# A change to a kernel

A Trainium2 kernel in raw Bass. Each change is traced through the code before it is run; then its result is given, and at the end why.

## The inputs

From the reference program:

~~~python
D_MODEL = 1024
BATCH = 1
SEQ = 256
DEPTH = 1
RET_HEADS = 4
RET_QK_DIM = 64
RET_V_DIM = 128
RET_CHUNK = 128
RET_WIDTH = RET_HEADS * RET_V_DIM
MOBA_HEADS = 8
MOBA_HEAD_DIM = 64
MOBA_WIDTH = MOBA_HEADS * MOBA_HEAD_DIM
MOBA_BLOCK = 256
MOBA_TOPK = 3
MOBA_QBLOCK = 64
REL_BUCKETS = 32
REL_MAX_DIST = 128
D_FF = -(-8 * D_MODEL // (3 * 256)) * 256
MIX_WIDTH = RET_WIDTH + MOBA_WIDTH
IN_COLS = 2 * RET_HEADS * RET_QK_DIM + 2 * RET_WIDTH + 3 * MOBA_WIDTH
EPS = 1e-6
ROPE_BASE = 10000.0
kernel_name = "hybrid_retention_moba_sandwich_block"
_drawn_inputs = setup_inputs
def setup_inputs(seed: int = 0) -> dict:
    key = jax.random.key(seed)
    ks = jax.random.split(key, 12)
    f32 = jnp.float32
    def w(k, shape, fan_in):
        return jax.random.normal(k, shape, f32) * fan_in ** -0.5
    def gain(k):
        return 1.0 + 0.02 * jax.random.normal(k, (DEPTH, D_MODEL), f32)
    return {
        "x": jax.random.normal(ks[0], (BATCH, SEQ, D_MODEL), f32),
        "w_in": w(ks[1], (DEPTH, D_MODEL, IN_COLS), D_MODEL),
        "w_out": w(ks[2], (DEPTH, MIX_WIDTH, D_MODEL), MIX_WIDTH),
        "pre_mix_norm": gain(ks[3]),
        "post_mix_norm": gain(ks[4]),
        "pre_ffn_norm": gain(ks[5]),
        "post_ffn_norm": gain(ks[6]),
        "rel_bias": 0.5 * jax.random.normal(ks[7], (REL_BUCKETS, MOBA_HEADS), f32),
        "w_gate": w(ks[8], (DEPTH, D_MODEL, D_FF), D_MODEL),
        "w_up": w(ks[9], (DEPTH, D_MODEL, D_FF), D_MODEL),
        "w_down": w(ks[10], (DEPTH, D_FF, D_MODEL), D_FF),
    }
def setup_inputs(seed=0):
    import zlib
    import numpy as np
    out = dict(_drawn_inputs(seed))
    spreads = {}
    factors = {'post_mix_norm': 3.484, 'pre_ffn_norm': 3.235, 'post_ffn_norm': 4.753}
    for name, (base, spread) in spreads.items():
        noise = np.random.default_rng([zlib.crc32(name.encode()), seed]).standard_normal(out[name].shape)
        drawn = base * np.exp(spread * noise) if base else spread * noise
        out[name] = __import__('jax').numpy.asarray(drawn.astype(out[name].dtype))
    for name, factor in factors.items():
        out[name] = (out[name] * factor).astype(out[name].dtype)
    return out
~~~

## The kernel

This version passes the check below. Parts that the changes do not touch are left out, as marked.

~~~python
import math
from contextlib import ExitStack
import numpy as np
import concourse.bass as bass
from concourse import mybir
F32 = mybir.dt.float32
F32R = mybir.dt.float32r
ALU = mybir.AluOpType
ACT = mybir.ActivationFunctionType
AX_X = mybir.AxisListType.X
P = 128
D = 1024
S = 256
NT = S // P
NK = D // P
RH, RD, RV = 4, 64, 128
MH, MD = 8, 64
# ... lines 18 to 21 left out
BUCKETS, MAX_DIST = 32, 128
CW = 512
UNIT = 1024
# ... lines 25 to 27 left out
UPG = NK * CW // UNIT
KPU = UNIT // CW
# ... lines 30 to 37 left out
RAW = 6
RING = 8
DRING = 4
LEAD = 5
MASKED = 1e30
REV = 2 * P + S // 2
Q_T, K_T, S0, RQK_T = 5, 9, 10, 18
PT_LAG, PV_LAG = 2, 3
# ... lines 46 to 52 left out
def hybrid_layer(nc, xt, x, g_in, g_post_mix, g_pre_ffn, g_post_ffn, rel_bias,
                 w_in, w_out, w_gu, w_dn, ident_c, rope_c, decay_c, bucket_c, bias_row, out):
    with ExitStack() as ctx:
        def sb(name, shape, dt=F32, scope=ctx):
            return scope.enter_context(nc.sbuf_tensor(name, shape, dt))
        def sem(name):
            return ctx.enter_context(nc.semaphore(name))
        raw = sb("raw", [P, RAW, UNIT])
        w_hi = sb("w_hi", [P, RING, UNIT], F32R)
        w_lo = sb("w_lo", [P, RING, UNIT], F32R)
        a_hi = sb("a_hi", [P, NK, S], F32R)
# ... lines 64 to 66 left out
        xs = sb("xs", [P, NT, D])
        xg = sb("xg", [P, NT, D])
        gm = sb("gm", [P, D])
        gp = sb("gp", [P, D])
        gf = sb("gf", [P, D])
        junk = sb("junk", [P, CW])
        ident = sb("ident", [P, P])
        gin = sb("gin", [P, NK])
        ms = sb("ms", [P, 4, NT, 2])
        va = sb("va", [P, 4, NT])
# ... lines 77 to 82 stand in the diff
        with ExitStack() as attn:
            v = sb("v", [P, NT, CW], scope=attn)
            rv = sb("rv", [P, NT, CW], scope=attn)
            decay = sb("decay", [P, RH, 3 * P], scope=attn)
            rope = sb("rope", [P, NT, 3, RD // 2], scope=attn)
            lmin = sb("lmin", [P, NT, MH], scope=attn)
            esum = sb("esum", [P, NT, MH], scope=attn)
# ... lines 90 to 92 left out
            with ExitStack() as early:
                xT = sb("xT", [P, NK, S], scope=early)
                qn = sb("qn", [P, NT, CW], scope=early)
                kn = sb("kn", [P, NT, CW], scope=early)
                rel = sb("rel", [BUCKETS + 1, MH], scope=early)
                bucket = sb("bucket", [BUCKETS + 1, REV], scope=early)
                brow = sb("brow", [MH, REV], scope=early)
            with ExitStack() as late:
# ... lines 101 to 104 left out
                with ExitStack() as mid:
                    bias = sb("bias", [P, MH, S], scope=mid)
                    qT = sb("qT", [P, MB, S], scope=mid)
                    kT = sb("kT", [P, MB, S], scope=mid)
                    pr = sb("pr", [P, 3, 3 * P], scope=mid)
                    pT = sb("pT", [P, 2, 3 * P], scope=mid)
                with ExitStack() as tail:
                    mix = sb("mix", [P, NT, D], scope=tail)
                    ret = sb("ret", [P, NT, CW], scope=tail)
                    gate = sb("gate", [P, NT, CW], scope=tail)
        with ExitStack() as ffn:
            d_hi = sb("d_hi", [P, DRING, UNIT], F32R, scope=ffn)
            d_lo = sb("d_lo", [P, DRING, UNIT], F32R, scope=ffn)
            h_hi = sb("h_hi", [P, NT, DN, P], F32R, scope=ffn)
            h_lo = sb("h_lo", [P, NT, DN, P], F32R, scope=ffn)
            sil = sb("sil", [P, NT, FG], scope=ffn)
            hid = sb("hid", [P, NT, FG], scope=ffn)
            res = sb("res", [P, NT, D], scope=ffn)
        bank01 = ctx.enter_context(nc.psum_tensor("bank01", [P, 2, CW], F32))
        bank23 = ctx.enter_context(nc.psum_tensor("bank23", [P, 2, CW], F32))
        bank45 = ctx.enter_context(nc.psum_tensor("bank45", [P, 2, CW], F32))
        bank67 = ctx.enter_context(nc.psum_tensor("bank67", [P, 2, CW], F32))
        pj = [bank01, bank23]
        wk = bank45
        po = bank67
        ro = bank01
        pm = [bank67, bank23]
        ph = bank45
        pg = bank01
# ... lines 134 to 146 stand in the diff
        ident_loaded = sem("ident_loaded")
        rope_loaded = sem("rope_loaded")
        decay_loaded = sem("decay_loaded")
        rel_loaded = sem("rel_loaded")
        rel_one = sem("rel_one")
        brow_done = sem("brow_done")
# ... lines 153 to 160 left out
        half_ready = sem("half_ready")
# ... lines 162 to 177 left out
        l_ready = sem("l_ready")
        p_ready = sem("p_ready")
# ... lines 180 to 192 left out
        xg_ready = sem("xg_ready")
        hg_ready = sem("hg_ready")
# ... lines 195 to 200 stand in the diff
        hid_ready = [sem(f"hid_ready{t}") for t in range(NT)]
        h_turned = [sem(f"h_turned{t}") for t in range(NT)]
        hhi_ready = [sem(f"hhi_ready{t}") for t in range(NT)]
        hlo_ready = [sem(f"hlo_ready{t}") for t in range(NT)]
# ... lines 205 to 211 stand in the diff
        def dn_n(g, j):
            if isinstance(g, int) and g == NF - 1:
# ... lines 214 to 216 left out
        def wait_raw(eng, n, rounds=0):
            eng.wait_ge(raw_loaded[n % RAW], 16 * rounds + 16 * (n // RAW + 1))
        def wait_factor(eng, what, t):
            eng.wait_ge(rstd_ready, FACTORS.index((what, t)) + 1)
        def wait_projection(eng, group, t):
            if t == 0:
                eng.wait_ge(proj_done, group + 1)
            else:
                eng.wait_ge(w_used, UPG * (group + 1))
        def wait_mixer(eng, t, c):
            if (t, c) == (1, 1):
                eng.wait_ge(w_used, N_IN + N_OUT)
            else:
                eng.wait_ge(wm_done, 2 * t + c + 1)
# ... lines 231 to 242 left out
        def _(sp):
            def load(n, slot, src):
# ... lines 245 to 252 stand in the diff
            for s in range(GU):
                load(base + s, (base + s) % RAW, w_gu[s])
            def group(g, n0):
                for s in range(GU):
                    load(gu_n(g, s), (n0 + s) % RAW, w_gu[GU * g + s])
                for j in range(DN):
                    load(dn_n(g - 1, j), (n0 + GU + j) % RAW, w_dn[DN * (g - 1) + j])
            group(1, gu_n(1, 0))
            group(2, gu_n(2, 0))
            with sp.Fori(3, NF - 1, 2) as g:
                group(g, gu_n(3, 0))
                group(g + 1, gu_n(4, 0))
# ... lines 265 to 272 stand in the diff
        @block.gpsimd
        def _(pool):
            def factor(i):
                what, t = FACTORS[i]
                src = rms4[:, t, :] if what == RET_ else va[:, what, t:t + 1]
                dst = rs4[:, t, :] if what == RET_ else rstd[:, what, t:t + 1]
                pool.wait_ge(var_ready, i + 1)
                pool.tensor_tensor(dst, src, half[:, 0:src.shape[1]], ALU.pow).then_inc(rstd_ready, 1)
            pool.memset(rel[BUCKETS:BUCKETS + 1, :], 1.0).then_inc(rel_one, 1)
            pool.wait_ge(rel_one, 1)
            pool.memset(half[:, :], -0.5).then_inc(half_ready, 1)
# ... lines 284 to 312 stand in the diff
                wait_raw(act, n)
                if n >= RING:
                    act.wait_ge(w_used, n - RING + 1)
                act.activation(w_hi[:, n % RING, :], raw[:, n % RAW, :], ACT.Copy).then_inc(hi_ready, 1)
            squared = [0]
            def squares(what, t, c, src):
                if squared[0]:
                    act.wait_ge(sq_done, squared[0])
# ... lines 321 to 345 stand in the diff
                    act.activation(dst[:, t, :], pj[group % 2][:, t, :], ACT.Copy,
                                   scale=scale(t)).then_inc(done, 1)
            def turned_out(dst, src, turned, done, order=lambda ap: ap):
                for t in range(NT):
                    act.wait_ge(turned, t + 1)
                    act.activation(dst[:, :, t * P:(t + 1) * P],
                                   order(src[:, t, :].rearrange("p (b i) -> p b i", i=P)), ACT.Copy
                                   ).then_inc(done, 1)
# ... lines 354 to 359 stand in the diff
                    wait_factor(act, X_, NT - 1)
                    rows_out(qn, 0, lambda t: nq[:, t:t + 1], q_nat)
                if u == Q_T + 1:
                    turned_out(qT, wk, q_turned, qT_ready, order=backwards)
                if u == 2 * UPG:
                    rows_out(kn, 1, r_x, k_nat)
                if u == K_T + 1:
# ... lines 367 to 379 stand in the diff
                    rows_out(rv, 4, r_x, rv_nat)
                if u == MIX_T + 1:
# ... lines 382 to 386 left out
                    act.wait_ge(ro_done, RH)
# ... lines 388 to 390 left out
            for t in range(NT):
                wait_projection(act, NG - 1, t)
                act.activation(gate[:, t, :], pj[1][:, t, :], ACT.Silu, scale=r_x(t)).then_inc(gate_ready, 1)
            for n in range(N_IN + LEAD, N_IN + N_OUT):
                hi_in(n)
            for t, b in ((0, 1), (1, 0)):
                act.wait_ge(mix_turned, NT + t + 1)
                act.activation(m_hi[:, 0:4, t * P:(t + 1) * P],
                               wk[:, b, :].rearrange("p (b i) -> p b i", i=P), ACT.Copy
# ... lines 400 to 421 stand in the diff
                a0 = N_IN + N_OUT + GU * g0 + s
                act.wait_ge(w_used, N_IN + N_OUT + GU * g + s - RING + 1)
                act.activation(w_hi[:, a0 % RING, :], raw[:, n0 % RAW, :], ACT.Copy).then_inc(hi_ready, 1)
            def hi_dn(g, j, g0):
                n0 = dn_n(g0, j)
                wait_raw(act, n0, g - g0)
                if not (isinstance(g, int) and DN * g + j < DRING):
                    act.wait_ge(d_used, DN * g + j - DRING + 1)
                act.activation(d_hi[:, (DN * g0 + j) % DRING, :], raw[:, n0 % RAW, :], ACT.Copy
                               ).then_inc(hi_ready, 1)
            def silu(g, t):
                wait_gate_up(act, g, t)
                if not (isinstance(g, int) and g == 0):
                    act.wait_ge(hid_ready[t], g)
                act.activation(sil[:, t, :], pg[:, t, 0:FG], ACT.Silu, scale=rstd[:, X1_, t:t + 1]
                               ).then_inc(sil_ready[t], 1)
            def h_hi_part(g, t):
                act.wait_ge(h_turned[t], g + 1)
                if not (isinstance(g, int) and g == 0):
                    wait_down(act, g - 1, t)
                act.activation(h_hi[:, t, :, :], pt[:, t, 0:FG].rearrange("p (b i) -> p b i", i=P),
                               ACT.Copy).then_inc(hhi_ready[t], 1)
            def group(g, g0, more=True):
# ... lines 445 to 464 stand in the diff
                group(g + 1, 3)
            group(NF - 1, NF - 1, more=False)
            h_hi_part(NF - 1, 1)
# ... lines 468 to 472 left out
        def _(dve):
            steps = [0]
            def small(ins):
                steps[0] += 1
                ins.then_inc(stat, 1)
                dve.wait_ge(stat, steps[0])
            def lo_in(n):
                dve.wait_ge(hi_ready, n + 1)
                dve.tensor_tensor(w_lo[:, n % RING, :], raw[:, n % RAW, :],
                                  w_hi[:, n % RING, :].bitcast(F32), ALU.subtract).then_inc(lo_ready, 1)
            def factor(what, t, squared):
                dve.wait_ge(sq_done, squared)
                dve.tensor_scalar(va[:, what, t:t + 1], ms[:, what, t, 0:1], ms[:, what, t, 1:2], EPS,
                                  ALU.add, ALU.add).then_inc(var_ready, 1)
            dve.wait_ge(gin_loaded, 16)
            for i in range(NK // KPU):
                dve.wait_ge(xt_loaded[i], 16)
                for k in range(KPU * i, KPU * (i + 1)):
                    dve.wait_ge(x_hi, k + 1)
# ... lines 492 to 498 stand in the diff
            wait_factor(dve, X_, NT - 1)
            dve.tensor_scalar(nq[:, :], rstd[:, X_, :], -1.0 / math.sqrt(MD), None, ALU.mult
                              ).then_inc(nq_ready, 1)
            def rotary(t):
                half = RD // 2
                r = rstd[:, X_, t:t + 1]
                src = pj[1][:, t, :].rearrange("p (n d) -> p n d", d=half)
                halves = pj[1][:, t, :].rearrange("p (n a d) -> p n a d", a=2, d=half)
                turned = rot_b[:, :].rearrange("p (n a d) -> p n a d", a=2, d=half)
                def table(i, n):
                    return rope[:, t, i:i + 1, :].broadcast_to([P, n, half])
                wait_projection(dve, 3, t)
                dve.scalar_tensor_tensor(out=rot[:, t, :].rearrange("p (n d) -> p n d", d=half), in0=src,
                                         scalar=r, in1=table(0, 4 * RH), op0=ALU.mult, op1=ALU.mult)
                dve.scalar_tensor_tensor(out=turned[:, :, 0, :], in0=halves[:, :, 1, :], scalar=r,
                                         in1=table(2, 2 * RH), op0=ALU.mult, op1=ALU.mult)
                small(dve.scalar_tensor_tensor(out=turned[:, :, 1, :], in0=halves[:, :, 0, :], scalar=r,
                                               in1=table(1, 2 * RH), op0=ALU.mult, op1=ALU.mult))
                dve.tensor_tensor(rot[:, t, :], rot[:, t, :], rot_b[:, :], ALU.add).then_inc(rot_ready, 1)
                dve.wait_ge(rot_ready, t + 1)
            def logits(h):
# ... lines 520 to 522 left out
                for t, (a, b) in enumerate([(0, P), (P, 3 * P)]):
                    ins = dve.tensor_tensor_reduce(out=pr[:, h % 3, a:b], in0=wk[:, 0, a:b],
                                                   in1=bias[:, h, P - t * P:S], scale=1.0,
                                                   scalar=3.0e38, op0=ALU.add, op1=ALU.min,
# ... lines 527 to 538 stand in the diff
                    logits(u - (S0 + 1))
                if 0 <= u - (S0 + PT_LAG + 1) < MH:
                    h = u - (S0 + PT_LAG + 1)
                    dve.wait_ge(pt_done, h + 1)
# ... lines 543 to 548 stand in the diff
                    dve.wait_ge(rs_done, h + 1)
                    dve.tensor_tensor(rs[:, h, :], wk[:, RS_BANK[h], 0:3 * P], decay[:, h, :], ALU.mult
                                      ).then_inc(rs_ready, 1)
                if u == S0 + PV_LAG + MH:
                    dve.wait_ge(p_ready, NT * MH)
                    small(dve.reciprocal(erec[:, :, :], esum[:, :, :]))
                    dve.wait_ge(pv_done, MH)
                    for t in range(NT):
                        dve.tensor_tensor(mix[:, t, CW:D].rearrange("p (h e) -> p h e", e=MD),
# ... lines 558 to 563 stand in the diff
                        dve.tensor_tensor(m_lo[:, 4:8, t * P:(t + 1) * P],
                                          backwards(wk[:, b, :].rearrange("p (b i) -> p b i", i=P)),
                                          m_hi[:, 4:8, t * P:(t + 1) * P].bitcast(F32), ALU.subtract
# ... lines 567 to 574 left out
                    for t in range(NT):
                        wait_factor(dve, RET_, t)
                        dve.tensor_tensor(ret[:, t, :].rearrange("p (h e) -> p h e", e=RV),
                                          ro[:, t, :].rearrange("p (h e) -> p h e", e=RV),
                                          rs4[:, t, :].unsqueeze(2).broadcast_to([P, RH, RV]),
                                          ALU.mult).then_inc(ret_ready, 1)
# ... lines 581 to 587 left out
            for t, b in ((0, 1), (1, 0)):
                dve.wait_ge(mhi_ready, NT + t + 1)
                dve.tensor_tensor(m_lo[:, 0:4, t * P:(t + 1) * P],
                                  wk[:, b, :].rearrange("p (b i) -> p b i", i=P),
                                  m_hi[:, 0:4, t * P:(t + 1) * P].bitcast(F32), ALU.subtract
                                  ).then_inc(mlo_ready, 1)
# ... lines 594 to 600 stand in the diff
                for c in range(2):
                    cols = slice(c * CW, (c + 1) * CW)
                    small(dve.scalar_tensor_tensor(out=mix[:, t, cols], in0=pm[t][:, c, :],
# ... lines 604 to 607 left out
            def a_lo_part(t, c):
                dve.wait_ge(ahi_ready, 2 * t + c + 1)
                dve.tensor_tensor(a_lo[:, 4 * c:4 * c + 4, t * P:(t + 1) * P],
                                  ph[:, c, :].rearrange("p (b i) -> p b i", i=P),
# ... lines 612 to 634 stand in the diff
                dve.wait_ge(hi_ready, gu_n(g, s) + 1)
                dve.tensor_tensor(w_lo[:, slot, :], raw[:, n0 % RAW, :], w_hi[:, slot, :].bitcast(F32),
                                  ALU.subtract).then_inc(lo_ready, 1)
            def lo_dn(g, j, g0):
                n0 = dn_n(g0, j)
                slot = (DN * g0 + j) % DRING
                dve.wait_ge(hi_ready, dn_n(g, j) + 1)
                dve.tensor_tensor(d_lo[:, slot, :], raw[:, n0 % RAW, :], d_hi[:, slot, :].bitcast(F32),
                                  ALU.subtract).then_inc(lo_ready, 1)
            def hidden(g, t):
                dve.wait_ge(sil_ready[t], g + 1)
                if not (isinstance(g, int) and g == 0):
                    dve.wait_ge(h_turned[t], g)
                dve.scalar_tensor_tensor(out=hid[:, t, :], in0=pg[:, t, FG:2 * FG],
                                         scalar=rstd[:, X1_, t:t + 1], in1=sil[:, t, :],
                                         op0=ALU.mult, op1=ALU.mult).then_inc(hid_ready[t], 1)
            def h_lo_part(g, t):
                dve.wait_ge(hhi_ready[t], g + 1)
                dve.tensor_tensor(h_lo[:, t, :, :], pt[:, t, 0:FG].rearrange("p (b i) -> p b i", i=P),
                                  h_hi[:, t, :, :].bitcast(F32), ALU.subtract).then_inc(hlo_ready[t], 1)
            def group(g, g0, more=True):
                if more:
# ... lines 657 to 671 stand in the diff
                group(g + 1, 3)
            group(NF - 1, NF - 1, more=False)
# ... lines 674 to 689 stand in the diff
                pe.matmul(acc, hi, wh, start=first, stop=False)
                pe.matmul(acc, hi, wl, start=False, stop=False)
# ... lines 692 to 694 left out
            def turn(dst, src, blocks, done):
                for b in range(blocks):
                    ins = pe.transpose(dst[:, b * P:(b + 1) * P], src[:, b * P:(b + 1) * P], ident[:, :])
# ... lines 698 to 709 stand in the diff
                            pe.wait_ge(q_nat, t + 1)
                        if g == 3:
# ... lines 712 to 715 left out
                            pe.wait_ge(rT_ready, t + 1)
                    for i in range(KPU):
# ... lines 718 to 723 stand in the diff
                                      first=(k == 0), last=(k == NK - 1))
# ... lines 725 to 730 stand in the diff
                    for t in range(NT):
                        pe.wait_ge(q_nat, t + 1)
                        turn(wk[:, t, :], qn[:, t, :], MB, q_turned)
# ... lines 734 to 738 left out
                if 0 <= u - S0 < MH:
# ... lines 740 to 743 left out
                    else:
                        pe.wait_ge(l_ready, h)
# ... lines 746 to 749 left out
                if 0 <= u - (S0 + PT_LAG) < MH:
                    h = u - (S0 + PT_LAG)
                    pe.wait_ge(p_ready, NT * (h + 1))
# ... lines 753 to 755 left out
                if 0 <= u - (S0 + PV_LAG) < MH:
                    h = u - (S0 + PV_LAG)
                    cols = slice(h * MD, (h + 1) * MD)
# ... lines 759 to 769 left out
                for h in RS_SLOT.get(u, []):
                    rows, b = head_rows(h), h // 2
                    if h == 0:
                        pe.wait_ge(rT_ready, NT)
                        pe.wait_ge(l_ready, MH)
                    elif h == 2:
                        pe.wait_ge(pT_ready, MH)
# ... lines 777 to 782 left out
                for h in RPV_SLOT.get(u, []):
                    cols = slice(h * RV, (h + 1) * RV)
# ... lines 785 to 791 left out
                if u == MIX_T:
                    for t, b in ((0, 1), (1, 0)):
# ... lines 794 to 800 stand in the diff
                        pe.wait_ge(lo_ready, n + 1)
                    ins = product(pm[t][:, c, :], m_hi[:, k, tile(t)], m_lo[:, k, tile(t)],
                                  w_hi[:, n % RING, c * CW:(c + 1) * CW],
                                  w_lo[:, n % RING, c * CW:(c + 1) * CW],
# ... lines 805 to 810 stand in the diff
                if t == 1:
# ... lines 812 to 818 left out
            for c in range(2):
                mixer(0, 1, c).then_inc(wm_done, 1)
            pe.wait_ge(mlo_ready, 2 * NT)
            def turn_scaled(t, c):
                pe.wait_ge(hg_ready, 2 * t + c + 1)
                if t == 1:
# ... lines 825 to 832 stand in the diff
                    pe.wait_ge(hid_ready[t], g)
                for s in range(GU):
                    a0 = N_IN + N_OUT + GU * g0 + s
                    if t == 0:
                        pe.wait_ge(lo_ready, (gu_n(g, s) if g0 else N_IN + N_OUT + s) + 1)
# ... lines 838 to 856 left out
            def down(g, t, g0, last=False):
                pe.wait_ge(hlo_ready[t], g + 1)
                if g0 == 0:
                    pe.wait_ge(x1_ready, t + 1)
                for c in range(2):
                    for j in range(DN):
                        slot = (DN * g0 + j) % DRING
                        if t == 0 and c == 0:
                            pe.wait_ge(lo_ready, dn_n(g, j) + 1)
# ... lines 866 to 875 left out
            def group(g, g0):
                gate_up(g, 0, g0)
                turn_hidden(g - 1, 1)
                down(g - 1, 0, g0 - 1)
                gate_up(g, 1, g0)
                turn_hidden(g, 0)
                down(g - 1, 1, g0 - 1)
# ... lines 883 to 901 left out
def _constants():
    ident = np.eye(P, dtype=np.float32)
    half = RD // 2
    inv = np.float32(10000.0) ** (-np.arange(half, dtype=np.float32) / np.float32(half))
    ang = (np.arange(S, dtype=np.float32)[:, None] * inv[None, :]).astype(np.float32).astype(np.float64)
    rope = np.stack([np.cos(ang), np.sin(ang), -np.sin(ang)], 1).astype(np.float32)
    rope = np.ascontiguousarray(rope.reshape(NT, P, 3, half).transpose(1, 0, 2, 3))
# ... lines 909 to 911 left out
    decay = np.where(dist >= 0, np.exp(np.maximum(dist, 0)[None] * log_gamma[:, None, None]), 0.0) * RD ** -0.5
    decay = np.ascontiguousarray(decay.transpose(1, 0, 2)).astype(np.float32)
    n = S - 1 - np.arange(REV)
    bucket = np.zeros((BUCKETS + 1, REV), np.float32)
    past = n >= 0
    bucket[_bucket(np.maximum(n, 0))[past], np.arange(REV)[past]] = -1.0
# ... lines 918 to 951 left out
~~~

## The check

Each version is built for the chip and then run in the instruction-level simulator with its race detector on. The run must end, and the outputs must be finite and agree with the reference within bounds. A version can fail by a data race, a semaphore race, a deadlock, NaN or inf, wrong values, a read of memory that it has not written, or a refusal by the build. The simulator fills memory that was never written with NaN and refuses most reads of bytes that still belong to an earlier tile. The race detector takes semaphore waits and drains, with what follows from them, as order. Queue order serves between TensorE's matmuls and transposes, except in the row-tile case below; on another engine it does not order a compute instruction's write after an earlier compute instruction's read, whatever the distance. It also counts as data races, when nothing orders them, two engines on one PSUM bank and 32-partition quadrant, reads included; two matmuls from different row tiles of one tiling mode into one bank and quadrant; and two Pool instructions in which different Q7 cores both read or both write the same 16 partitions, the cores being counted from each operand's start partition. A wait on an engine's compute instruction covers its earlier compute instructions. Most reads of SBUF or PSUM bytes last written under another tensor's name are refused, padding included.

## Change 1, to the kernel above

~~~diff
--- before.py
+++ after.py
@@ -77,6 +77,7 @@
         rstd = sb("rstd", [P, 4, NT])
         nq = sb("nq", [P, NT])
         half = sb("half", [P, RH])
+        warm = sb("warm", [P, RH])
         X_, MIX_, X1_, F_ = range(4)
         RET_ = 4
         FACTORS = [(what, t) for what in (X_, RET_, MIX_, X1_, F_) for t in range(NT)]
@@ -134,13 +135,16 @@
         pt = bank45
         pf = [bank67, bank23]
         raw_loaded = [sem(f"raw_loaded{i}") for i in range(RAW)]
+        warmed = sem("warmed")
+        hi_half = sem("hi_half")
+        lo_half = sem("lo_half")
         hi_ready = sem("hi_ready")
         lo_ready = sem("lo_ready")
         w_used = sem("w_used")
         d_used = sem("d_used")
         xt_loaded = [sem(f"xt_loaded{i}") for i in range(NK // KPU)]
         gin_loaded = sem("gin_loaded")
-        x_loaded = sem("x_loaded")
+        x_loaded = [sem(f"x_loaded{t}") for t in range(NT)]
         gm_loaded = sem("gm_loaded")
         gp_loaded = sem("gp_loaded")
         gf_loaded = sem("gf_loaded")
@@ -195,6 +199,7 @@
         hg_turned = sem("hg_turned")
         ahi_ready = sem("ahi_ready")
         alo_ready = sem("alo_ready")
+        mixn_ready = sem("mixn_ready")
         x1_ready = sem("x1_ready")
         gu_done = sem("gu_done")
         sil_ready = [sem(f"sil_ready{t}") for t in range(NT)]
@@ -205,7 +210,8 @@
         dn_done = sem("dn_done")
         f_done = sem("f_done")
         res_part = sem("res_part")
-        res_ready = sem("res_ready")
+        res_left = sem("res_left")
+        res_right = sem("res_right")
         out_stored = sem("out_stored")
         def gu_n(g, s):
             return N_IN + N_OUT + GU + PER * (g - 1) + s
@@ -245,8 +251,26 @@
                 if not (isinstance(n, int) and n < RAW):
                     sp.wait_ge(lo_ready, n - RAW + 1)
                 sp.dma_start(raw[:, slot, :], src).then_inc(raw_loaded[slot], 16)
+            sp.dma_start(gin[:, :], g_in).then_inc(gin_loaded, 16)
             for n in range(N_IN):
+                if n < NK // KPU:
+                    sp.dma_start(xT[:, KPU * n:KPU * (n + 1), :], xt[:, KPU * n:KPU * (n + 1), :]
+                                 ).then_inc(xt_loaded[n], 16)
+                if 4 <= n < 4 + NT:
+                    sp.dma_start(xs[:, n - 4, :], x[(n - 4) * P:(n - 3) * P, :]).then_inc(x_loaded[n - 4], 16)
+                if n == 6:
+                    sp.dma_start(ident[:, :], ident_c).then_inc(ident_loaded, 16)
                 load(n, n % RAW, w_in[n])
+                if n == 10:
+                    sp.dma_start(rope[:, :, :, :], rope_c).then_inc(rope_loaded, 16)
+                if n == 12:
+                    sp.dma_start(decay[:, :, :], decay_c).then_inc(decay_loaded, 16)
+                if n == 14:
+                    sp.dma_start(gp[:, :], g_pre_ffn.broadcast_to([P, D])).then_inc(gp_loaded, 16)
+                if n == 16:
+                    sp.dma_start(gm[:, :], g_post_mix.broadcast_to([P, D])).then_inc(gm_loaded, 16)
+                if n == 18:
+                    sp.dma_start(gf[:, :], g_post_ffn.broadcast_to([P, D])).then_inc(gf_loaded, 16)
             for i in range(N_OUT):
                 load(N_IN + i, (N_IN + i) % RAW, w_out[i])
             base = N_IN + N_OUT
@@ -265,8 +289,8 @@
             for j in range(DN):
                 load(dn_n(NF - 1, j), dn_n(NF - 1, j) % RAW, w_dn[DN * (NF - 1) + j])
             for t in range(NT):
-                for c in range(2):
-                    sp.wait_ge(res_ready, 2 * t + c + 1)
+                for c, ready in ((0, res_left), (1, res_right)):
+                    sp.wait_ge(ready, t + 1)
                     sp.dma_start(out[t * P:(t + 1) * P, c * CW:(c + 1) * CW],
                                  res[:, t, c * CW:(c + 1) * CW]).then_inc(out_stored, 16)
             sp.wait_ge(out_stored, 16 * 2 * NT)
@@ -284,29 +308,32 @@
             pool.wait_ge(half_ready, 1)
             pool.dma_start(rel[0:BUCKETS, :], rel_bias).then_inc(rel_loaded, 16)
             pool.dma_start(bucket[:, :], bucket_c).then_inc(rel_loaded, 16)
-            pool.dma_start(ident[:, :], ident_c).then_inc(ident_loaded, 16)
-            pool.dma_start(xs[:, :, :], x.rearrange("(t p) d -> p t d", p=P)).then_inc(x_loaded, 16)
-            pool.dma_start(gm[:, :], g_post_mix.broadcast_to([P, D])).then_inc(gm_loaded, 16)
-            pool.dma_start(gp[:, :], g_pre_ffn.broadcast_to([P, D])).then_inc(gp_loaded, 16)
             pool.wait_ge(brow_ready, 1)
             pool.dma_start(bias_row, brow[:, :]).then_inc(brow_stored, 16)
             pool.wait_ge(brow_stored, 16)
             pool.dma_start(bias[:, :, :], bass.AP(bias_row.tensor, 0, [[1, P], [REV, MH], [1, S]])
                            ).then_inc(bias_loaded, 16)
-            pool.dma_start(rope[:, :, :, :], rope_c).then_inc(rope_loaded, 16)
-            pool.dma_start(decay[:, :, :], decay_c).then_inc(decay_loaded, 16)
-            pool.dma_start(gf[:, :], g_post_ffn.broadcast_to([P, D])).then_inc(gf_loaded, 16)
             for i in range(NT):
                 factor(i)
-            pool.wait_ge(x_loaded, 16)
             pool.wait_ge(gp_loaded, 16)
             pool.wait_ge(gm_loaded, 16)
             for t in range(NT):
+                pool.wait_ge(x_loaded[t], 16)
                 pool.tensor_tensor(xg[:, t, :], xs[:, t, :], gp[:, :], ALU.mult).then_inc(xg_ready, 1)
             pool.wait_ge(xg_ready, NT)
             pool.tensor_tensor(gp[:, :], gm[:, :], gp[:, :], ALU.mult).then_inc(xg_ready, 1)
-            for i in range(NT, len(FACTORS)):
-                factor(i)
+            for what in (RET_, MIX_):
+                for t in range(NT):
+                    factor(FACTORS.index((what, t)))
+            for t in range(NT):
+                pool.wait_ge(mixn_ready, t + 1)
+                pool.tensor_tensor(xs[:, t, :], xs[:, t, :], mix[:, t, :], ALU.add).then_inc(x1_ready, 1)
+                factor(FACTORS.index((X1_, t)))
+            for t in range(NT):
+                factor(FACTORS.index((F_, t)))
+                pool.wait_ge(res_part, 2 * t + 1)
+                pool.tensor_tensor(res[:, t, 0:CW], res[:, t, 0:CW], xs[:, t, 0:CW], ALU.add
+                                   ).then_inc(res_left, 1)
         @block.scalar
         def _(act):
             def hi_in(n):
@@ -321,25 +348,27 @@
                 squared[0] += 1
                 act.activation(junk[:, 0:CW], src, ACT.Square, scale=1.0 / math.sqrt(D),
                                accum_out=ms[:, what, t, c:c + 1]).then_inc(sq_done, 1)
-            for i in range(NK // KPU):
-                act.dma_start(xT[:, KPU * i:KPU * (i + 1), :], xt[:, KPU * i:KPU * (i + 1), :]
-                              ).then_inc(xt_loaded[i], 16)
-                if i == 0:
-                    act.dma_start(gin[:, :], g_in).then_inc(gin_loaded, 16)
+            act.wait_ge(half_ready, 1)
+            act.activation(warm[:, :], half[:, :], ACT.Copy).then_inc(warmed, 1)
             act.wait_ge(gin_loaded, 16)
             for i in range(NK // KPU):
                 act.wait_ge(xt_loaded[i], 16)
                 for k in range(KPU * i, KPU * (i + 1)):
                     act.activation(a_hi[:, k, :], xT[:, k, :], ACT.Copy, scale=gin[:, k:k + 1]
                                    ).then_inc(x_hi, 1)
-                hi_in(i)
+                    if i == 0:
+                        wait_raw(act, 0)
+                        act.activation(w_hi[:, 0, k * CW:(k + 1) * CW], raw[:, 0, k * CW:(k + 1) * CW],
+                                       ACT.Copy).then_inc(hi_half if k == 0 else hi_ready, 1)
+                if i > 0:
+                    hi_in(i)
+            hi_in(4)
+            for t in range(NT):
+                act.wait_ge(x_loaded[t], 16)
+                for c in range(2):
+                    squares(X_, t, c, xs[:, t, c * CW:(c + 1) * CW])
             act.wait_ge(brow_done, 1)
             act.activation(brow[:, :], wk[0:MH, 0, 0:REV], ACT.Copy).then_inc(brow_ready, 1)
-            hi_in(4)
-            act.wait_ge(x_loaded, 16)
-            for t in range(NT):
-                for c in range(2):
-                    squares(X_, t, c, xs[:, t, c * CW:(c + 1) * CW])
             def rows_out(dst, group, scale, done):
                 for t in range(NT):
                     wait_projection(act, group, t)
@@ -354,6 +383,13 @@
             def r_x(t):
                 return rstd[:, X_, t:t + 1]
             for u in range(N_IN):
+                if 0 <= u - (S0 + 1) < MH:
+                    h = u - (S0 + 1)
+                    act.wait_ge(l_ready, h + 1)
+                    for t, (a, b) in enumerate([(0, P), (P, 3 * P)]):
+                        act.activation(pr[:, h % 3, a:b], pr[:, h % 3, a:b], ACT.Exp,
+                                       bias=lmin[:, t, h:h + 1], scale=-1.0,
+                                       accum_out=esum[:, t, h:h + 1]).then_inc(p_ready, 1)
                 hi_in(u + LEAD)
                 if u == UPG:
                     act.wait_ge(nq_ready, 1)
@@ -367,13 +403,6 @@
                     turned_out(kT, wk, k_turned, kT_ready)
                 if u == 3 * UPG:
                     rows_out(v, 2, r_x, v_nat)
-                if 0 <= u - (S0 + 1) < MH:
-                    h = u - (S0 + 1)
-                    act.wait_ge(l_ready, h + 1)
-                    for t, (a, b) in enumerate([(0, P), (P, 3 * P)]):
-                        act.activation(pr[:, h % 3, a:b], pr[:, h % 3, a:b], ACT.Exp,
-                                       bias=lmin[:, t, h:h + 1], scale=-1.0,
-                                       accum_out=esum[:, t, h:h + 1]).then_inc(p_ready, 1)
                 if u == RQK_T + 1:
                     turned_out(rT, bank23, r_turned, rT_ready)
                 if u == 5 * UPG:
@@ -400,22 +429,24 @@
                                ).then_inc(mhi_ready, 1)
             for s in range(GU):
                 hi_in(N_IN + N_OUT + s)
-            for t in range(NT):
+            def mixer_squares(t, c):
+                wait_mixer(act, t, c)
+                squares(MIX_, t, c, pm[t][:, c, :])
+            def a_hi_part(t, c):
+                act.wait_ge(hg_turned, 2 * t + c + 1)
+                act.activation(a_hi[:, 4 * c:4 * c + 4, t * P:(t + 1) * P],
+                               ph[:, c, :].rearrange("p (b i) -> p b i", i=P), ACT.Copy
+                               ).then_inc(ahi_ready, 1)
+            def x1_squares(t):
+                act.wait_ge(x1_ready, t + 1)
                 for c in range(2):
-                    wait_mixer(act, t, c)
-                    squares(MIX_, t, c, pm[t][:, c, :])
-                for c in range(2):
-                    act.wait_ge(hg_turned, 2 * t + c + 1)
-                    act.activation(a_hi[:, 4 * c:4 * c + 4, t * P:(t + 1) * P],
-                                   ph[:, c, :].rearrange("p (b i) -> p b i", i=P), ACT.Copy
-                                   ).then_inc(ahi_ready, 1)
-                if t == 0:
-                    act.wait_ge(x1_ready, 1)
-                    for c in range(2):
-                        squares(X1_, 0, c, xs[:, 0, c * CW:(c + 1) * CW])
-            act.wait_ge(x1_ready, 2)
-            for c in range(2):
-                squares(X1_, 1, c, xs[:, 1, c * CW:(c + 1) * CW])
+                    squares(X1_, t, c, xs[:, t, c * CW:(c + 1) * CW])
+            mixer_squares(0, 0)
+            mixer_squares(0, 1)
+            mixer_squares(1, 0)
+            a_hi_part(0, 0)
+            mixer_squares(1, 1)
+            a_hi_part(0, 1)
             def hi_gu(g, s, g0):
                 n0 = gu_n(g0, s)
                 wait_raw(act, n0, g - g0)
@@ -445,20 +476,29 @@
                 if more:
                     for s in range(GU - 1):
                         hi_gu(g + 1, s, g0 + 1)
-                if g0 == 0:
-                    wait_factor(act, X1_, 0)
                 silu(g, 0)
-                if g0 > 0:
-                    h_hi_part(g - 1, 1)
+                h_hi_part(g - 1, 1)
                 if more:
                     hi_gu(g + 1, GU - 1, g0 + 1)
                 for j in range(DN):
                     hi_dn(g, j, g0)
-                if g0 == 0:
-                    wait_factor(act, X1_, 1)
                 silu(g, 1)
                 h_hi_part(g, 0)
-            group(0, 0)
+            hi_gu(1, 0, 1)
+            a_hi_part(1, 0)
+            hi_gu(1, 1, 1)
+            a_hi_part(1, 1)
+            x1_squares(0)
+            hi_gu(1, 2, 1)
+            wait_factor(act, X1_, 0)
+            silu(0, 0)
+            hi_gu(1, 3, 1)
+            x1_squares(1)
+            hi_dn(0, 0, 0)
+            wait_factor(act, X1_, 1)
+            silu(0, 1)
+            h_hi_part(0, 0)
+            hi_dn(0, 1, 0)
             group(1, 1)
             with act.Fori(2, NF - 2, 2) as g:
                 group(g, 2)
@@ -492,7 +532,13 @@
                     dve.scalar_tensor_tensor(out=a_lo[:, k, :], in0=xT[:, k, :], scalar=gin[:, k:k + 1],
                                              in1=a_hi[:, k, :].bitcast(F32), op0=ALU.mult,
                                              op1=ALU.subtract).then_inc(x_lo, 1)
-                lo_in(i)
+                    if i == 0:
+                        cols = slice(k * CW, (k + 1) * CW)
+                        dve.wait_ge(hi_half if k == 0 else hi_ready, 1)
+                        dve.tensor_tensor(w_lo[:, 0, cols], raw[:, 0, cols], w_hi[:, 0, cols].bitcast(F32),
+                                          ALU.subtract).then_inc(lo_half if k == 0 else lo_ready, 1)
+                if i > 0:
+                    lo_in(i)
             lo_in(4)
             for t in range(NT):
                 factor(X_, t, 2 * t + 2)
@@ -527,12 +573,6 @@
                                                    accum_out=lmin[:, t, h:h + 1])
                 ins.then_inc(l_ready, 1)
             for u in range(N_IN):
-                lo_in(u + LEAD)
-                if u == 4 * UPG:
-                    dve.wait_ge(rope_loaded, 16)
-                    rotary(0)
-                if u == 4 * UPG + 1:
-                    rotary(1)
                 if 0 <= u - (S0 + 1) < MH:
                     if u == S0 + 1:
                         dve.wait_ge(bias_loaded, 16)
@@ -543,6 +583,13 @@
                     if h >= 2:
                         dve.wait_ge(pv_done, h - 1)
                     dve.tensor_copy(pT[:, h % 2, :], wk[:, 1, 0:3 * P]).then_inc(pT_ready, 1)
+                if u <= S0 + PT_LAG + MH:
+                    lo_in(u + LEAD)
+                if u == 4 * UPG:
+                    dve.wait_ge(rope_loaded, 16)
+                    rotary(0)
+                if u == 4 * UPG + 1:
+                    rotary(1)
                 for h in RS_SLOT.get(u - 1, []):
                     if h == 0:
                         dve.wait_ge(decay_loaded, 16)
@@ -558,6 +605,8 @@
                                           po[:, t, :].rearrange("p (h e) -> p h e", e=MD),
                                           erec[:, t, :].unsqueeze(2).broadcast_to([P, MH, MD]),
                                           ALU.mult).then_inc(mix_ready, 1)
+                if u > S0 + PT_LAG + MH:
+                    lo_in(u + LEAD)
                 if u == MIX_T + 1:
                     for t, b in ((0, 1), (1, 0)):
                         dve.wait_ge(mhi_ready, t + 1)
@@ -594,7 +643,6 @@
             for s in range(GU):
                 lo_in(N_IN + N_OUT + s)
             def scaled(t):
-                factor(MIX_, t, 10 if t else 6)
                 if t == 0:
                     dve.wait_ge(xg_ready, NT + 1)
                 wait_factor(dve, MIX_, t)
@@ -612,23 +660,17 @@
                                   a_hi[:, 4 * c:4 * c + 4, t * P:(t + 1) * P].bitcast(F32), ALU.subtract
                                   ).then_inc(alo_ready, 1)
             def residual(t):
-                small(dve.scalar_tensor_tensor(out=mix[:, t, :].rearrange("p (c d) -> p c d", c=2),
-                                               in0=pm[t][:, :, :],
-                                               scalar=rstd[:, MIX_, t:t + 1],
-                                               in1=gm[:, :].rearrange("p (c d) -> p c d", c=2),
-                                               op0=ALU.mult, op1=ALU.mult))
-                dve.tensor_tensor(xs[:, t, :], xs[:, t, :], mix[:, t, :], ALU.add).then_inc(x1_ready, 1)
+                dve.scalar_tensor_tensor(out=mix[:, t, :].rearrange("p (c d) -> p c d", c=2),
+                                         in0=pm[t][:, :, :], scalar=rstd[:, MIX_, t:t + 1],
+                                         in1=gm[:, :].rearrange("p (c d) -> p c d", c=2),
+                                         op0=ALU.mult, op1=ALU.mult).then_inc(mixn_ready, 1)
             dve.wait_ge(gm_loaded, 16)
+            factor(MIX_, 0, 6)
             scaled(0)
             a_lo_part(0, 0)
+            factor(MIX_, 1, 8)
             a_lo_part(0, 1)
-            residual(0)
             scaled(1)
-            a_lo_part(1, 0)
-            a_lo_part(1, 1)
-            residual(1)
-            factor(X1_, 0, 8)
-            factor(X1_, 1, 12)
             def lo_gu(g, s, g0):
                 n0 = gu_n(g0, s)
                 slot = (N_IN + N_OUT + GU * g0 + s) % RING
@@ -657,15 +699,28 @@
                     for s in range(GU - 1):
                         lo_gu(g + 1, s, g0 + 1)
                 hidden(g, 0)
-                if g0 > 0:
-                    h_lo_part(g - 1, 1)
+                h_lo_part(g - 1, 1)
                 if more:
                     lo_gu(g + 1, GU - 1, g0 + 1)
                 for j in range(DN):
                     lo_dn(g, j, g0)
                 hidden(g, 1)
                 h_lo_part(g, 0)
-            group(0, 0)
+            residual(0)
+            a_lo_part(1, 0)
+            lo_gu(1, 0, 1)
+            a_lo_part(1, 1)
+            residual(1)
+            lo_gu(1, 1, 1)
+            factor(X1_, 0, 10)
+            lo_gu(1, 2, 1)
+            hidden(0, 0)
+            lo_gu(1, 3, 1)
+            factor(X1_, 1, 12)
+            lo_dn(0, 0, 0)
+            hidden(0, 1)
+            h_lo_part(0, 0)
+            lo_dn(0, 1, 0)
             group(1, 1)
             with dve.Fori(2, NF - 2, 2) as g:
                 group(g, 2)
@@ -674,16 +729,19 @@
             h_lo_part(NF - 1, 1)
             dve.wait_ge(gf_loaded, 16)
             for t in range(NT):
-                factor(F_, t, 12 + 2 * t + 2)
+                if t == 0:
+                    factor(F_, 0, 14)
                 wait_factor(dve, F_, t)
                 for c in range(2):
                     cols = slice(c * CW, (c + 1) * CW)
                     dve.scalar_tensor_tensor(out=res[:, t, cols], in0=pf[t][:, c, :],
                                              scalar=rstd[:, F_, t:t + 1], in1=gf[:, cols],
                                              op0=ALU.mult, op1=ALU.mult).then_inc(res_part, 1)
-                    dve.wait_ge(res_part, 2 * t + c + 1)
-                    dve.tensor_tensor(res[:, t, cols], res[:, t, cols], xs[:, t, cols], ALU.add
-                                      ).then_inc(res_ready, 1)
+                if t == 0:
+                    factor(F_, 1, 16)
+                dve.wait_ge(res_part, 2 * t + 2)
+                dve.tensor_tensor(res[:, t, CW:D], res[:, t, CW:D], xs[:, t, CW:D], ALU.add
+                                  ).then_inc(res_right, 1)
         @block.tensor
         def _(pe):
             def product(acc, hi, lo, wh, wl, first, last):
@@ -698,12 +756,12 @@
                 ins.then_inc(done, 1)
             def head_rows(h):
                 return slice(64 * (h % 2), 64 * (h % 2) + 64)
-            pe.wait_ge(rel_one, 1)
-            pe.wait_ge(rel_loaded, 32)
-            pe.matmul(wk[0:MH, 0, 0:REV], rel[:, :], bucket[:, :], start=True, stop=True).then_inc(brow_done, 1)
             for u in range(N_IN):
                 g, s = divmod(u, UPG)
-                pe.wait_ge(lo_ready, u + 1)
+                if u == 0:
+                    pe.wait_ge(lo_half, 1)
+                else:
+                    pe.wait_ge(lo_ready, u + 1)
                 for t in range(NT):
                     if s == 0:
                         if g == 2:
@@ -718,6 +776,8 @@
                         k = KPU * s + i
                         if g == 0 and t == 0:
                             pe.wait_ge(x_lo, k + 1)
+                            if k == 1:
+                                pe.wait_ge(lo_ready, 1)
                         ins = product(pj[g % 2][:, t, :], a_hi[:, k, tile(t)], a_lo[:, k, tile(t)],
                                       w_hi[:, u % RING, i * CW:(i + 1) * CW],
                                       w_lo[:, u % RING, i * CW:(i + 1) * CW],
@@ -725,6 +785,11 @@
                     if s == UPG - 1 and t == 0:
                         ins.then_inc(proj_done, 1)
                 ins.then_inc(w_used, 1)
+                if u == 1:
+                    pe.wait_ge(rel_one, 1)
+                    pe.wait_ge(rel_loaded, 32)
+                    pe.matmul(wk[0:MH, 0, 0:REV], rel[:, :], bucket[:, :], start=True, stop=True
+                              ).then_inc(brow_done, 1)
                 if u == Q_T:
                     pe.wait_ge(ident_loaded, 16)
                     pe.wait_ge(brow_ready, 1)
@@ -794,7 +859,7 @@
                         pe.wait_ge(mix_ready, t + 1)
                         pe.wait_ge(rs_ready, 3 if b else 4)
                         turn(wk[:, b, :], mix[:, t, CW:D], 4, mix_turned)
-            def mixer(t, part, c):
+            def mixer(t, part, c, between=None):
                 for i in range(4 * part, 4 * part + 4):
                     k, n = WOUT_K[i], N_IN + i
                     if t == 0:
@@ -805,6 +870,8 @@
                                   first=(i == 0), last=(i == N_OUT - 1))
                     if t == 1 and c == 1:
                         ins.then_inc(w_used, 1)
+                    if between and i == 4 * part + 1:
+                        between()
                 return ins
             for t, b in ((0, 1), (1, 0)):
                 pe.wait_ge(mlo_ready, t + 1)
@@ -825,8 +892,7 @@
                     pe.wait_ge(alo_ready, c + 1)
                 turn(ph[:, c, :], xg[:, t, c * CW:(c + 1) * CW], 4, hg_turned)
             mixer(1, 1, 0).then_inc(wm_done, 1)
-            turn_scaled(0, 0)
-            mixer(1, 1, 1)
+            mixer(1, 1, 1, between=lambda: turn_scaled(0, 0))
             turn_scaled(0, 1)
             def gate_up(g, t, g0, hook=None):
                 if not (isinstance(g, int) and g == 0):
~~~

### Trace

1. Hunks in order.
 - SBUF gains `warm`; new semaphores are `warmed`, `hi_half`, `lo_half`, `mixn_ready`, `res_left`, `res_right`, and `x_loaded` becomes a pair.
 - SP takes over the `gin`, `xT`, `xs`, `ident`, `rope`, `decay`, `gp`, `gm`, `gf` loads, and the output store waits on two semaphores.
 - Pool loses those loads, and gains the `xs + mix` add and the left `res` add.
 - ACT gains the warm copy and a split unit 0, moves squares before `brow`, moves Exp before `hi_in`, and writes group 0 out by hand.
 - DVE splits unit 0, moves `lo_in`, makes `residual` only write `mix`, writes group 0 out, and keeps the right `res` add.
 - PE waits on `lo_half`, moves the bucket matmul after `u == 1`, and puts `turn_scaled(0, 0)` inside `mixer(1, 1, 1)`.

2. `warm` is written by ACT from `half`. Pool writes all four columns of `half` before `half_ready`, and ACT has `wait_ge(half_ready, 1)`. It costs 16 bytes, and nothing reads `warm`. Closed.

3. SP loads. `xT` piece n precedes unit n for n=0..3; `xs` goes at n=4 and 5, all with no `lo_ready` wait. `ident` precedes unit 6. `rope` follows load 10, which waits `lo_ready >= 5`; `gm` follows load 16 (`>= 11`), `gf` load 18 (`>= 13`). Does DVE need any of these first? Its rotary is at u=16, after `lo_in` of unit 21. Pool waits for `gp` only after the bias load and the X factors, and these need nothing beyond the first units. No cycle.

4. Unit 0. At k=0 ACT bumps `hi_half`, DVE subtracts and bumps `lo_half`, and PE uses columns 0..511 after `lo_half`. At k=1 `hi_ready` becomes 1, then `lo_ready` 1, and PE waits for it at `k == 1`. Each half is written before its read. `lo_ready` 1 also covers the earlier half on DVE, so slot 0 of `raw` is free for unit 6. Closed.

5. Bucket matmul. PE reaches it after units 0 and 1, which need `lo_ready` 2 and `x_lo` 4. ACT has passed units 0..4 and the four X squares by then without needing `brow`, and DVE needs `sq_done` 4 only. Pool then gets `brow_ready` and does factors 0 and 1. No cycle.

6. Main-loop reorder. At u=11 DVE does `logits(0)`, ACT does Exp 0, then both do unit 16. PE's slot 10 needs `lo_ready` 11, already given, and `kT_ready` 2, which ACT raises at u=10, before Exp 0. At u=21 DVE waits `pv_done` 8, supplied at PE slot 20, which needs `lo_ready` 21; `lo_in(25)` has passed. No deadlock.

7. Square counts. After X: 4. `mixer_squares(0,0)`, `(0,1)` give 6, `(1,0)` 7, `(1,1)` 8; `x1_squares(0)` gives 10 and `(1)` 12, then 14 and 16. DVE's factor arguments are 6, 8, 10, 12, 14, 16. The `var_ready` order is MIX0, MIX1, X1 0, X1 1, F0, F1, as in `FACTORS`. Pool's factor order agrees.

8. Group-0 rings. With base = `N_IN + N_OUT`, `hi_gu(1, s, 1)` waits `w_used >= base - 3 + s`, so `base` at s=3, met when the mixer ends. Its raw unit `base + 4 + s` needs `lo_ready >= base - 1 + s`, already reached for s=3 (`base + 2`). `hi_dn(0,0,0)` and `(0,1,0)` use units base+8 and base+9; DVE subtracts in that same order. Closed.

9. `residual(1)` writes `mix[:, 1, :]` and bumps `mixn_ready`. `a_lo_part(1, 1)` before it waits on ACT, which waits on PE's transposes of the scaled data, so the old `mix` reads are covered. PE's `down` waits `x1_ready`, now raised by Pool after `mixn_ready`, so the PSUM reads of `pm` are covered too.

10. The reader of `mix` moved to Pool, so who next writes those bytes? `mix` stands in `tail`, inside `attn`; the `ffn` tensors reuse that range. Pool runs, for t=0: add, `factor(X1_, 0)`; for t=1: `wait_ge(mixn_ready, 2)`, then the add reading `mix[:, 1, :]`. ACT's `silu(0, 0)` waits `wait_factor(act, X1_, 0)`, raised before that t=1 add. `x1_squares(1)`, which would wait for it, comes after `silu(0, 0)`. The wait on gate/up concerns PE work and does not follow from Pool's second add. `silu(0, 0)` writing `sil[:, 0, :]` is therefore unordered with Pool's read of `mix[:, 1, :]`. DVE's `hidden(0, 0)` writing `hid[:, 0, :]` follows only `sil_ready` and is unordered too. In the old order DVE did the add for both t before `factor(X1_, 0, 8)`.

11. Do the bytes coincide? With FG=256, DN=2, DRING=4: `d_hi` 0..16384, `d_lo` to 32768, `h_hi` to 34816, `h_lo` to 36864, `sil` to 38912 (t=0: 36864..37888), `hid` to 40960 (t=0: 38912..39936). `attn` begins 4096 + 4096 + 6144 + 768 + 64 + 64 = 15232. The left-out allocation lines number 3 + 3 + 4, and exactly ten used tensors have no printed line: `a_lo`, `m_hi`, `m_lo`, `erec`, `rms4`, `rs4`, `rot`, `rot_b`, `rT`, `rs`. The natural reading puts the first three beside `a_hi`, the three small ones (128 bytes) in `attn`, and the last four (4096 + 2048 + 4096 + 6144 = 16384) in `late`. `mix` then starts at 31744, and `mix[:, 1, :]` is 35840..39936. It contains both `sil[:, 0, :]` and `hid[:, 0, :]`. The exact placement is in unprinted lines; any start between 28672 and 35840 gives an overlap.

12. Timing there: DVE finishes `residual(1)` before `factor(X1_, 0, 10)`, so when Pool ends the power op for t=0 its t=1 add can start at once, and it streams 1024 elements. ACT gets `rstd_ready` at that same moment and starts `silu` as soon as its unit copies and gate product are done. No semaphore separates them.

13. Later `ffn` writes: `h_hi_part(0, 0)` and both `hi_dn` follow `x1_squares(1)`, which waits `x1_ready` 2. They are ordered.

14. Tail: Pool adds `res` columns 0..511 after `res_part` 2t+1, DVE adds 512..1023 after 2t+2; the halves are disjoint and SP waits on the matching semaphore. `pool.tensor_tensor` uses SBUF operands only, as the Trainium skill's PSUM page demands of GpSimd. `turn_scaled(0, 0)` inside the mixer writes bank 4, while the accumulation is in bank 3. Closed.

15. Weighing: no deadlock or count error appears. The one open access is Pool's read of `mix[:, 1, :]` against the writes of `sil[:, 0, :]` and `hid[:, 0, :]` under a reused address. The order is missing on every schedule, the overlap rests on a layout inferred from line counts. The forecast is a data race.

Verdict before the run: it fails with a data race (chance of passing: 22 in 100).

### Result

The version failed with a data race.

~~~text
RaceCondition: Single-core race (core 0)
WRITE(sil) without proper synchronization with prior op READ(mix) which is Pool instruction #23, but this WRITE is only synchronized with Pool instructions through #22.
Prior Instruction I-340 :  PL TensorTensor wait:S[mixn_ready]>=2 out=[dt.float32@xs_set+1024:[[2048, 128], [1, 1024]]] in=[dt.float32@xs_set+1024:[[2048, 128], [1, 1024]], dt.float32@mix_set+1024:[[2048, 128], [1, 1024]]] op=AluOpType.add  update:S[x1_ready]++1
Current Instruction I-586 : ACT Activation wait:S[gu_done]>=1 out=[dt.float32@sil_set:[[512, 128], [1, 256]]] in=[dt.float32@bank01_set:[[1024, 128], [1, 256]], 0, dt.float32@rstd_set+4:[[8, 128], [1, 1]], 0] func=ActivationFunctionType.Silu  update:S[sil_ready0]++1
~~~

## Trying a fix

Step 10 found this fault. Pool #23, waiting `mixn_ready` 2, is the add reading `mix_set+1024`; ACT's `silu(0, 0)` writes `sil`, ordered only through #22, likely `factor(X1_, 0)`. ACT needs `x1_ready` 2 first; `hidden(0, 0)` then inherits that order through `sil_ready[0]`.

~~~diff
--- before.py
+++ after.py
@@ -492,4 +492,5 @@
             hi_gu(1, 2, 1)
             wait_factor(act, X1_, 0)
+            act.wait_ge(x1_ready, NT)
             silu(0, 0)
             hi_gu(1, 3, 1)
~~~

`x1_ready` reaches 2 only when Pool's second add is complete, so `sil` and, behind `sil_ready[0]`, `hid` come after the read of `mix`. No cycle appears: that add needs `residual(1)`, whose `a_hi_part` copies and unit `hi_gu(1, 0, 1)` precede the new wait, and the square count 10 is met too. No count or space changes. The remaining risk is a later fault, in the tail or in left-out lines, that the stop hid. Chance of passing: 87 in 100.

The patched version passed the check.

The passing run confirms that the wait orders the reported write of `sil` after Pool's second add. `hid` through `sil_ready[0]` follows from the code; no run tested that pair alone. The patched version was not run on a chip. The fault is cured: the bytes stay shared and the missing order is supplied. What is given up is the chance for Pool's second add to overlap `silu(0, 0)` and the work that stands behind it, such as `hi_gu(1, 3, 1)` and `hidden(0, 0)`.

## Why change 1 failed

The rule is in the code and the message: a wait on one compute result of an engine covers its compute instructions before it, not a read issued after it. In the passing kernel DVE issued both adds before `factor(X1_, 0, 8)`, so `wait_factor(act, X1_, 0)` covered both.

On a chip the Trainium skill's architecture page says engines synchronize only through semaphores, so Pool could read SiLU values as `mix` (not run).

The trace in hindsight. The forecast was right, by the real cause. Step 10 decided it, with step 11 giving the overlap. The result confirms that overlap for `sil`, which rested on left-out allocation lines and a guess at their order; the message's row of 512 elements also confirms FG=256. The exact start 31744 stays inferred.

Step 1 is false where it says that Pool loses all the loads SP takes over: `gin` and `xT` were loaded by ACT. Nothing rests on it. Step 5 is false in "by then": nothing orders ACT's copy of unit 4 or its X squares before the bucket matmul. The conclusion needs only that they do not wait for `brow`, and it holds.

The second pair named in step 10, `hid[:, 0, :]` against the same Pool read, is likely real but was not reported.

To carry over. When the last read of a tensor moves, to another engine or later on its own, check that each next write to its bytes is ordered after that read: a wait on that engine's earlier result does not cover a read issued after it.
